# A change to a kernel

A Trainium2 kernel in Tile for eight cores. Each change is traced through the code before it is run; then its result is given, and at the end why.

## The inputs

From the reference program:

~~~python
D_MODEL = 1024
BATCH = 1
SEQ = 512
DEPTH = 1
DEC_BATCH = 1
DEC_SEQ = 512
PAST_LEN = 128
GRID_W = 64
HEAD_DIM = 64
N_Q_HEADS = 8
N_KV_HEADS = 2
Q_GROUP = N_Q_HEADS // N_KV_HEADS
ATTN_W = N_Q_HEADS * HEAD_DIM
KV_W = N_KV_HEADS * HEAD_DIM
LRU_W = D_MODEL - ATTN_W
LRU_BLOCKS = 8
LRU_BLOCK_DIM = LRU_W // LRU_BLOCKS
CONV_W = 4
LRU_C = 8.0
N_EXPERTS = 16
EXPERT_CAPACITY_FACTOR = 2
D_EXPERT = D_MODEL
Q_BLOCK = 128
ROPE_THETA = 10000.0
EPS = 1e-6
IN_W = ATTN_W + 2 * KV_W + 2 * LRU_W
kernel_name = "hybrid_gqa_rglru_ec_moe_encoder"
_drawn_inputs = setup_float32
def setup_float32(seed: int = 0) -> dict:
    key = jax.random.key(0)
    ks = jax.random.split(key, 20)
    f32 = jnp.float32
    nrm = lambda k, shape, s: jax.random.normal(k, shape, f32) * s
    u = jax.random.uniform(ks[12], (DEPTH, 2, LRU_W), f32, minval=0.9, maxval=0.999)
    a_base = u ** (1.0 / LRU_C)
    lam = jnp.log(a_base) - jnp.log1p(-a_base)
    return {
        "x_prompt": nrm(ks[0], (BATCH, SEQ, D_MODEL), 1.0),
        "x_sample": nrm(ks[1], (DEC_BATCH, DEC_SEQ, D_MODEL), 1.0),
        "norm1_g": 1.0 + nrm(ks[2], (DEPTH, D_MODEL), 0.02),
        "w_in": nrm(ks[3], (DEPTH, D_MODEL, IN_W), D_MODEL ** -0.5),
        "q_norm_g": 1.0 + nrm(ks[4], (DEPTH, HEAD_DIM), 0.02),
        "k_norm_g": 1.0 + nrm(ks[5], (DEPTH, HEAD_DIM), 0.02),
        "conv_w": nrm(ks[6], (DEPTH, CONV_W, LRU_W), CONV_W ** -0.5),
        "conv_b": nrm(ks[7], (DEPTH, LRU_W), 0.02),
        "lru_w_r": nrm(ks[8], (DEPTH, 2, LRU_BLOCKS, LRU_BLOCK_DIM, LRU_BLOCK_DIM), LRU_BLOCK_DIM ** -0.5),
        "lru_b_r": nrm(ks[9], (DEPTH, 2, LRU_W), 0.02),
        "lru_w_i": nrm(ks[10], (DEPTH, 2, LRU_BLOCKS, LRU_BLOCK_DIM, LRU_BLOCK_DIM), LRU_BLOCK_DIM ** -0.5),
        "lru_b_i": nrm(ks[11], (DEPTH, 2, LRU_W), 0.02),
        "lru_lambda": lam,
        "w_out": nrm(ks[13], (DEPTH, D_MODEL, D_MODEL), D_MODEL ** -0.5),
        "norm2_g": 1.0 + nrm(ks[14], (DEPTH, D_MODEL), 0.02),
        "router_w": nrm(ks[15], (DEPTH, D_MODEL, N_EXPERTS), D_MODEL ** -0.5),
        "exp_w_gate": nrm(ks[16], (DEPTH, N_EXPERTS, D_MODEL, D_EXPERT), D_MODEL ** -0.5),
        "exp_w_up": nrm(ks[17], (DEPTH, N_EXPERTS, D_MODEL, D_EXPERT), D_MODEL ** -0.5),
        "exp_w_down": nrm(ks[18], (DEPTH, N_EXPERTS, D_EXPERT, D_MODEL), D_EXPERT ** -0.5),
    }
def setup_float32(seed=0):
    import zlib
    import numpy as np
    out = dict(_drawn_inputs(seed))
    spreads = {}
    factors = {'norm1_g': 3.412,
     'q_norm_g': 8.0,
     'k_norm_g': 8.0,
     'lru_b_r': 8.0,
     'lru_b_i': 7.82,
     'norm2_g': 3.828}
    for name, (base, spread) in spreads.items():
        noise = np.random.default_rng([zlib.crc32(name.encode()), seed]).standard_normal(out[name].shape)
        drawn = base * np.exp(spread * noise) if base else spread * noise
        out[name] = __import__('jax').numpy.asarray(drawn.astype(out[name].dtype))
    for name, factor in factors.items():
        out[name] = (out[name] * factor).astype(out[name].dtype)
    return out
def setup_inputs():
    return {k: jnp.asarray(v).astype(jnp.bfloat16) for k, v in setup_float32(0).items()}
~~~

## The kernel

This version passes the check below. Parts that the changes do not touch are left out, as marked.

~~~python
import numpy as np
import ml_dtypes
import concourse.bass as bass
from concourse import mybir
from concourse.replica_groups import get_cc_xor_peer_info
BF = mybir.dt.bfloat16
HF = mybir.dt.float16
F32 = mybir.dt.float32
AF = mybir.ActivationFunctionType
OP = mybir.AluOpType
AX = mybir.AxisListType
NARMS = 512
G8 = [list(range(8))]
EPS = 1e-6
def input_shard_spec():
    c4 = ("core_b", "hbm")
    c8 = ("core_a", "core_b", "hbm")
    return {
        "conv_w": (None, None, c4),
        "conv_b": (None, c4),
        "lru_w_r": (None, None, c4, None, None),
        "lru_b_r": (None, None, c4),
# ... lines 23 to 29 left out
def _tables():
    t = np.arange(512)
    row, col = (t // 64).astype(np.float32), (t % 64).astype(np.float32)
    inv = (10000.0 ** (-np.arange(0, 32, 2, dtype=np.float32) / 32)).astype(np.float32)
    ra, ca = row[:, None] * inv[None], col[:, None] * inv[None]
    C = np.concatenate([np.cos(ra), np.cos(ra), np.cos(ca), np.cos(ca)], 1)
    S = np.concatenate([-np.sin(ra), np.sin(ra), -np.sin(ca), np.sin(ca)], 1)
# ... lines 37 to 39 left out
    iota = np.tile(np.arange(1, 65, dtype=np.float32), (128, 1))
# ... lines 41 to 49 left out
def kernel(tc, ins, outs):
    nc = tc.nc
    V, A, T, P, S = nc.vector, nc.scalar, nc.tensor, nc.gpsimd, nc.sync
# ... lines 53 to 57 left out
    pid = S.partition_id()
    apid = A.partition_id()
# ... lines 60 to 62 left out
    with tc.sbuf_pool(name="wt", bufs=1) as wp, tc.sbuf_pool(name="per", bufs=1) as pp, \
            tc.psum_pool(name="ps", bufs=8) as psp:
        def ps(dt=F32, shape=(128, 512)):
            return psp.tile(list(shape), dt, tag="ps", name="ps")
        def coll(out, in_, pat, kind):
            with tc.collective(replica_groups=G8, shared_outs=[out], sems=1) as cc:
                (r,) = cc.sems
                inc = cc.remote_dma_broadcast_einops(out, in_, remote_sem=r, **{kind: pat})
                cc.wait_inc(r, inc, acquire=[out])
        def warm(rhs, n):
            w = ps()
            for _ in range(n):
                T.matmul(w[:, 0:rhs.shape[-1]], idb, rhs, start=True, stop=True)
        WG = [wp.tile([128, 8, 1024], BF, name=f"wg{e}") for e in range(2)]
        WU = [wp.tile([128, 8, 1024], BF, name=f"wu{e}") for e in range(2)]
        cf = pp.tile([128, 128], F32, name="cf")
        cb = pp.tile([128, 448], BF, name="cb")
        selb = pp.tile([48, 2, 128], BF, name="selb")
        idh = pp.tile([128, 128], HF, name="idh")
        idf = cf[:]
        idb, tri, oneb, iot = cb[:, 0:128], cb[:, 128:256], cb[:, 256:384], cb[:, 384:448]
        prm = pp.tile([128, 32], F32, name="prm")
        xo = pp.tile([128, 1024], BF, name="xo")
        xn = pp.tile([128, 1024], F32, name="xn")
        h2 = pp.tile([128, 1024], BF, name="h2")
        T3 = pp.tile([48, 8, 128], BF, name="T3")
        HB = pp.tile([128, 2, 8, 512], BF, name="HB")
        H2 = HB
        with tc.sbuf_pool(name="ph1", bufs=1) as p1:
            g2b = p1.tile([128, 1024], BF, name="g2b")
            wo = p1.tile([128, 8, 1024], BF, name="wo")
# ... lines 94 to 96 left out
            raw1 = p1.tile([8, 128], BF, name="raw1")
            P.dma_start(out=raw1[:], in_=ins["norm1_g"][0, :].rearrange("(k p) -> k p", p=128))
            xd = []
            def after_x(i, t):
                tc.add_manual_dep(i.ins, xd[t].ins.name, mybir.DependencyInfo(mybir.DependencyClass.Sync, mybir.DependencyReason.DATA), reason="x tile")
            lamc = p1.tile([128, 2], BF, name="lamc")
# ... lines 103 to 115 left out
            raw = p1.tile([32, 128], BF, name="raw")
# ... lines 117 to 123 left out
            gq = p1.tile([128, 2, 64], BF, name="gq")
            P.dma_start(out=gq[:, 0, :], in_=ins["q_norm_g"][:, :].to_broadcast([128, 64]))
            P.dma_start(out=gq[:, 1, :], in_=ins["k_norm_g"][:, :].to_broadcast([128, 64]))
            rope = p1.tile([128, 4, 2, 64], F32, name="rope")
            bd = p1.tile([128, 4, 128], BF, name="bd")
            P.memset(bd[:], 0.0)
            rwb = p1.tile([128, 8, 16], BF, name="rwb")
            def load_w(w, nm, e):
                for k in range(8):
                    for hh in range(2):
                        S.dma_start(out=w[:, k, hh * 512:(hh + 1) * 512],
                                    in_=ins[nm][0, e, k * 128:(k + 1) * 128, hh * 512:(hh + 1) * 512])
# ... lines 136 to 152 left out
            prm1 = p1.tile([128, 8], F32, name="prm1")
# ... lines 154 to 158 left out
            ss = p1.tile([128, 8], F32, name="ss")
            rs = p1.tile([128, 4], F32, name="rs")
            jk = p1.tile([128, 1024], BF, name="jk")
            jkv = p1.tile([128, 1024], BF, name="jkv")
            mhalf = pp.tile([128, 12], F32, name="mhalf")
# ... lines 164 to 174 left out
            epq = p1.tile([128, 4], F32, name="epq")
            V.tensor_scalar(epq[:], ss[:, 4:8], EPS, None, op0=OP.mult)
            xg = p1.tile([128, 8, 512], HF, tag="xg", name="xg")
            xl = p1.tile([128, 8, 512], HF, tag="xl", name="xl")
            xrp = ps()
            qps = [ps(), None]
            def tr(k):
                tp = ps(BF, (128, 512))
                for t in range(4):
                    i = T.transpose(tp[:, t * 128:(t + 1) * 128], xt[:, t, k * 128:(k + 1) * 128], idb)
                    after_x(i, t)
                with tc.issue_after(sqs[2].ins):
                    lx = A.activation(xg[:, k, :], tp[:], AF.Copy, scale=g1(k))
                V.scalar_tensor_tensor(xl[:, k, :], tp[:], g1(k), xg[:, k, :], op0=OP.mult, op1=OP.subtract)
                return lx
            def qkv(tt, k):
                qv = qps[tt][:].rearrange("p (t f) -> p t f", t=2)
                for u in range(2):
                    t = 2 * tt + u
                    T.matmul(qv[:, u, :], xg[:, k, t * 128:(t + 1) * 128], wa[:, k, 0:256], start=k == 0 and u == 0, stop=False, skip_group_check=True)
                for u in range(2):
                    t = 2 * tt + u
                    T.matmul(qv[:, u, 0:192], xl[:, k, t * 128:(t + 1) * 128], wa[:, k, 0:192], start=False, stop=k == 7, skip_group_check=True)
            RB = p1.tile([128, 512], F32, name="RB")
            rs3 = p1.tile([128, 3, 4], BF, name="rs3")
            rsr = p1.tile([128, 4], F32, name="rsr")
# ... lines 201 to 203 left out
            rsp = P.tensor_tensor(rs3[:, 2, :], rsr[:], rs3[:, 1, :], op=OP.subtract)
            def rowbc():
                rps = ps()
                for t in range(4):
                    for w in range(3):
                        T.matmul(rps[:, t * 128:(t + 1) * 128], rs3[:, w, t:t + 1].to_broadcast([128, 128]), idb, start=w == 0, stop=w == 2)
                A.activation(RB[:], rps[:], AF.Copy)
            hb = p1.tile([128, 4], F32, name="hb")
            def params():
                pt = ps(BF, (128, 32))
                T.transpose(pt[:], raw[:], idb[0:32, 0:32])
                V.tensor_copy(prm[:], pt[:])
                with tc.issue_after(rsp.ins):
                    P.tensor_scalar(hb[:], prm[:, 21:25], 0.5, None, op0=OP.mult)
            def xrm(k):
                T.matmul(xrp[:], wa[:, k, 256:384], xg[:, k, :], start=k == 0, stop=False)
                T.matmul(xrp[:], wa[:, k, 256:384], xl[:, k, :], start=False, stop=k == 7)
# ... lines 221 to 234 left out
            W2 = p1.tile([128, 2, 2, 16], BF, name="W2")
            w2f = p1.tile([128, 3, 16], F32, name="w2f")
            tT = HB[:, 0, 0:6, :].rearrange("p a b -> p (a b)").rearrange("p (d k f) -> p d k f", d=3, k=8)
            XL = pp.tile([128, 16], F32, name="XL")
            def w2_t(kd):
                for q in range(2):
                    tp = ps(BF, (128, 512))
                    for i in range(4):
                        k = 4 * q + i
                        if kd < 2:
                            src = wo[:, bass.ds(tpid % 4 + 4 * kd, 1), k * 128:(k + 1) * 128].rearrange("p o f -> p (o f)")
                        else:
                            src = xo[:, k * 128:(k + 1) * 128]
                        T.transpose(tp[:, i * 128:(i + 1) * 128], src, idb)
                    A.copy(tT[:, kd, 4 * q:4 * q + 4, :].rearrange("p a b -> p (a b)"), tp[:])
            def w2_m(kd):
                wp_ = ps()
                for k in range(8):
                    T.matmul(wp_[:, 0:32], tT[:, kd, k, :], rwh[:, k, :, :].rearrange("p a b -> p (a b)"), start=k == 0, stop=k == 7)
                A.activation(w2f[:, kd, :], wp_[:, 16:32], AF.Copy)
                if kd < 2:
                    V.tensor_tensor(w2f[:, kd, :], wp_[:, 0:16], w2f[:, kd, :], op=OP.add)
                    V.tensor_copy(W2[:, kd, 0, :], w2f[:, kd, :])
                    V.tensor_tensor(W2[:, kd, 1, :], w2f[:, kd, :], W2[:, kd, 0, :], op=OP.subtract)
                else:
                    V.tensor_tensor(XL[:], wp_[:, 0:16], w2f[:, kd, :], op=OP.add)
# ... lines 261 to 263 left out
            xr = p1.tile([128, 516], F32, name="xr")
# ... lines 265 to 267 left out
            qk32 = p1.tile([128, 4, 3, 64], F32, name="qk32")
            sq = p1.tile([128, 4, 3, 64], F32, tag="sq", name="sq")
            va = p1.tile([128, 4, 64], HF, name="va")
# ... lines 271 to 280 left out
            lamt = p1.tile([128, 12], F32, name="lamt")
            lam = lamc[:]
            V.tensor_scalar(lamt[:, 0:2], lam, -1.0, None, op0=OP.mult)
            V.tensor_tensor(lamt[:, 2:4], lam, lamt[:, 0:2], op=OP.min)
            with tc.issue_after(lx.ins):
                A.activation(lamt[:, 4:6], lamt[:, 2:4], AF.Exp)
            V.tensor_scalar(lamt[:, 6:8], lamt[:, 4:6], 1.0, None, op0=OP.add)
            A.activation(lamt[:, 8:10], lamt[:, 6:8], AF.Ln)
            V.tensor_scalar(lamt[:, 2:4], lamt[:, 6:8], -1.0, None, op0=OP.add)
            V.tensor_tensor(lamt[:, 4:6], lamt[:, 4:6], lamt[:, 2:4], op=OP.subtract)
            V.reciprocal(lamt[:, 6:8], lamt[:, 6:8])
            V.tensor_tensor(lamt[:, 4:6], lamt[:, 4:6], lamt[:, 6:8], op=OP.mult)
            V.tensor_tensor(lamt[:, 8:10], lamt[:, 8:10], lamt[:, 4:6], op=OP.add)
            V.tensor_scalar(lamt[:, 0:2], lamt[:, 0:2], 0.0, None, op0=OP.max)
            V.tensor_tensor(lamt[:, 8:10], lamt[:, 8:10], lamt[:, 0:2], op=OP.add)
            A.activation(lamt[:, 10:12], lamt[:, 8:10], AF.Tanh)
            s4 = p1.tile([128, 2], F32, name="s4")
            n4 = p1.tile([128, 2], F32, name="n4")
            V.tensor_scalar(s4[:], lamt[:, 8:10], 4.0, None, op0=OP.mult)
            V.tensor_scalar(n4[:], lamt[:, 8:10], -4.0, None, op0=OP.mult)
            cs = p1.tile([128, 4, 3, 64], F32, name="cs")
            sn = p1.tile([128, 4, 3, 64], F32, name="sn")
            gsw = p1.tile([128, 2, 2, 2, 16], BF, name="gsw")
            with tc.issue_after(rsp.ins):
                P.tensor_scalar(gq[:, 0, :], gq[:, 0, :], 0.125, None, op0=OP.mult)
            for qk in range(2):
                src = gq[:, qk, :].rearrange("p (a b c) -> p a b c", a=2, b=2)
                with tc.issue_after(rsp.ins):
                    P.tensor_copy(gsw[:, qk, :, 0, :], src[:, :, 1, :])
                    P.tensor_copy(gsw[:, qk, :, 1, :], src[:, :, 0, :])
            for j in (0, 2):
                qk = 0 if j < 2 else 1
                with tc.issue_after(rsp.ins):
                    P.tensor_tensor(cs[:, :, j, :], rope[:, :, 0, :], gq[:, qk, :].unsqueeze(1).to_broadcast([128, 4, 64]), op=OP.mult)
                P.tensor_tensor(sn[:, :, j, :], rope[:, :, 1, :],
# ... lines 316 to 318 left out
            rwg = p1.tile([128, 8, 16], F32, name="rwg")
            rwh = p1.tile([128, 8, 2, 16], BF, name="rwh")
# ... lines 321 to 323 left out
            xc = p1.tile([128, 512], F32, name="xc")
            V.tensor_scalar(xc[:], xr[:, 0:512], prm[:, 16:17], prm[:, 20:21], op0=OP.mult, op1=OP.add)
            for tap in range(1, 4):
                V.scalar_tensor_tensor(xc[:], xr[:, tap:tap + 512], prm[:, 16 + tap:17 + tap], xc[:], op0=OP.mult, op1=OP.add)
            s12 = p1.tile([128, 4, 3], F32, name="s12")
            rt = p1.tile([128, 4, 3, 64], F32, name="rt")
            qh = p1.tile([128, 4, 4, 2, 64], HF, name="qh")
            P.memset(qh[:, :, 3, 1, :], 0.0)
            swv = lambda ap: ap.rearrange("p t j (a b c) -> p (t j) a b c", a=2, b=2)
            def qkstat(tt):
                z = slice(2 * tt, 2 * tt + 2)
                for hf in range(2):
                    P.tensor_tensor(swv(rt[:, z])[:, :, :, hf, :], swv(qk32[:, z])[:, :, :, 1 - hf, :], swv(sn[:, z])[:, :, :, hf, :], op=OP.mult)
                V.tensor_reduce(s12[:, z, :], sq[:, z], axis=AX.X, op=OP.add)
                st = V.scalar_tensor_tensor(s12[:, z, :], s12[:, z, :], 1.0 / 64, epq[:, z].unsqueeze(2).to_broadcast([128, 2, 3]), op0=OP.mult, op1=OP.add)
                sf = s12[:, z, :].rearrange("p a b -> p (a b)")
                P.tensor_tensor(sf, sf, mhalf[:, 0:6], op=OP.pow)
                return st
            def qknorm(tt):
                z = slice(2 * tt, 2 * tt + 2)
                with tc.issue_after(st1.ins if tt else st0.ins):
                    V.tensor_tensor(qk32[:, z], qk32[:, z], cs[:, z], op=OP.mult)
                V.tensor_tensor(qk32[:, z], qk32[:, z], rt[:, z], op=OP.add)
                V.tensor_tensor(qk32[:, z], qk32[:, z], s12[:, z, :].unsqueeze(3).to_broadcast([128, 2, 3, 64]), op=OP.mult)
                A.activation(qh[:, z, 0:3, 0, :], qk32[:, z], AF.Copy)
                V.tensor_tensor(qh[:, z, 0:2, 1, :], qk32[:, z, 0:2, :], qh[:, z, 0:2, 0, :], op=OP.subtract)
                A.activation(qh[:, z, 2, 1, :], qh[:, z, 2, 0, :], AF.Copy)
                V.tensor_tensor(qh[:, z, 3, 0, :], qk32[:, z, 2, :], qh[:, z, 2, 0, :], op=OP.subtract)
            TH, AA, YY, HS = {}, [], [], []
            def gates(d):
                for j in range(2):
                    lp = ps()
                    T.matmul(lp[:], bd[:, 2 * j + d, :], xch[:], start=True, stop=False)
                    T.matmul(lp[:], bd[:, 2 * j + d, :], xcl[:], start=False, stop=True)
                    th = p1.tile([128, 512], F32, name=f"th{d}{j}")
                    A.activation(th[:], lp[:], AF.Tanh, bias=hb[:, 2 * j + d:2 * j + d + 1], scale=0.5)
                    TH[d, j] = th
            def decay(d):
                a = p1.tile([128, 512], F32, name=f"la{d}")
                y = p1.tile([128, 512], F32, name=f"ly{d}")
                a2 = p1.tile([128, 512], F32, tag=f"lq{d}", name=f"lq{d}")
                A.activation(a[:], TH[d, 0][:], AF.Exp, bias=n4[:, d:d + 1], scale=n4[:, d:d + 1])
                A.activation(y[:], TH[d, 0][:], AF.Tanh, bias=s4[:, d:d + 1], scale=s4[:, d:d + 1])
                P.tensor_tensor(a2[:], a[:], a[:], op=OP.mult)
                V.scalar_tensor_tensor(TH[d, 1][:], TH[d, 1][:], 1.0, xc[:], op0=OP.add, op1=OP.mult)
                V.scalar_tensor_tensor(y[:], a2[:], 1.0, y[:], op0=OP.add, op1=OP.mult)
                AA.append(a)
                YY.append(y)
            st0 = qkstat(0)
            st1 = qkstat(1)
            xch = p1.tile([128, 512], HF, name="xch")
            xcl = p1.tile([128, 512], HF, name="xcl")
            A.activation(xch[:], xc[:], AF.Copy)
            with tc.issue_after(st1.ins):
                V.tensor_tensor(xcl[:], xc[:], xch[:], op=OP.subtract)
            qknorm(0)
# ... lines 380 to 382 left out
            QT = [p1.tile([128, 512], HF, name=f"qT{j}") for j in range(4)]
            for j in (2, 0, 3, 1):
# ... lines 385 to 387 left out
                if j == 3:
                    A.activation(QT[j][:], tp[:], AF.Copy)
                else:
                    V.tensor_copy(QT[j][:], tp[:])
            KH, KL = QT[2], QT[3]
            PQ = p1.tile([128, 8, 512], HF, tag="xg", name="PQ")
            nm = p1.tile([128, 8], F32, name="nm")
            den = p1.tile([128, 8], F32, name="den")
            rden = p1.tile([128, 3, 8], BF, name="rden")
            rdf = p1.tile([128, 8], F32, name="rdf")
            RD = p1.tile([128, 512], F32, name="RD")
            SP, SX, PTS, PTC = {}, {}, {}, {}
            def scores(i):
                h, t = i // 4, i % 4
                sp = SP[i] = ps()
                q = slice(t * 128, (t + 1) * 128)
                T.matmul(sp[:], QT[h][:, q], KH[:], start=True, stop=False)
                T.matmul(sp[:], QT[h][0:64, q], KL[0:64, :], start=False, stop=True)
                V.tensor_reduce(nm[:, i:i + 1], sp[:], axis=AX.X, op=OP.max, negate=True)
            def soft(i):
                SX[i] = A.activation(PQ[:, i, :], SP[i][:], AF.Exp, bias=nm[:, i:i + 1], accum_out=den[:, i:i + 1])
            def ptr(i):
                tp = ps(HF, (128, 512))
                for kt in range(4):
                    i_ = T.transpose(tp[:, kt * 128:(kt + 1) * 128], PQ[:, i, kt * 128:(kt + 1) * 128], idh[:])
                pt_ = PTS[i] = p1.tile([128, 512], HF, tag="pt_", bufs=4, name="pt_")
                if i > 5:
                    A.activation(pt_[:], tp[:], AF.Copy)
                else:
                    PTC[i] = V.tensor_copy(pt_[:], tp[:])
                return i_
            def pv(i):
                h, t = i // 4, i % 4
                hr, q = slice(h * 64, (h + 1) * 64), slice(t * 128, (t + 1) * 128)
                for kt in range(4):
                    i_ = T.matmul(ot[hr, q], va[:, kt, :], PTS[i][:, kt * 128:(kt + 1) * 128], start=kt == 0, stop=kt == 3, skip_group_check=True)
                return i_
            def rdiv(i0, i1):
                z = slice(i0, i1)
                V.reciprocal(rdf[:, z], den[:, z])
                V.tensor_copy(rden[:, 0, z], rdf[:, z])
                return V.tensor_tensor(rden[:, 1, z], rdf[:, z], rden[:, 0, z], op=OP.subtract)
            def rowden(i0, i1):
                for i in range(i0, i1):
                    h, t = i // 4, i % 4
                    hr, q = slice(h * 64, (h + 1) * 64), slice(t * 128, (t + 1) * 128)
                    for w in range(2):
                        i_ = T.matmul(rp[hr, q], rden[:, w, i:i + 1].to_broadcast([128, 64]), idb, start=w == 0, stop=w == 1, skip_group_check=True)
                return i_
            gu = p1.tile([128, 512], F32, name="gu")
            g3 = p1.tile([128, 512], F32, name="g3")
# ... lines 439 to 448 left out
            A.activation(g3[:], gu[:], AF.Square)
            P.tensor_scalar(g3[:], g3[:], 0.044715, 1.0, op0=OP.mult, op1=OP.add)
            P.tensor_tensor(g3[:], g3[:], gu[:], op=OP.mult)
            w2_m(0)
# ... lines 453 to 456 left out
            gth = A.activation(g3[:], g3[:], AF.Tanh, scale=0.7978845608028654)
            with tc.issue_after(gth.ins):
                A.activation(YY[0][:], YY[0][:], AF.Sqrt, scale=0.0625)
                sq1 = A.activation(YY[1][:], YY[1][:], AF.Sqrt, scale=0.0625)
# ... lines 461 to 468 left out
            for d in range(2):
                (P if d else V).tensor_tensor(YY[d][:], YY[d][:], TH[d, 1][:], op=OP.mult)
            P.tensor_scalar(g3[:], g3[:], 1.0, None, op0=OP.add)
            P.tensor_tensor(gu[:], g3[:], gu[:], op=OP.mult)
            with tc.issue_after(sq1.ins):
                for i in range(4, 8):
                    soft(i)
            M = p1.tile([128, 2, 4, 2, 128], HF, tag="xl", name="M")
            Ml = p1.tile([128, 2, 4, 128], HF, name="Ml")
            v4 = lambda ap: ap.rearrange("p (a b) -> p a b", a=4)
            def scan(d):
                a, y = AA[d], YY[d]
                h = p1.tile([128, 512], F32, tag=f"lq{d}", name=f"lh{d}")
                if d == 0:
                    V.tensor_tensor_scan(h[:], a[:], y[:], 0.0, op0=OP.mult, op1=OP.add)
                else:
                    V.tensor_tensor_scan(h[:, ::-1], a[:, ::-1], y[:, ::-1], 0.0, op0=OP.mult, op1=OP.add)
                HS.append(h)
            scan(0)
            pv(3)
            rowden(0, 4)
            ptr(4)
            ptr(5)
            with tc.issue_after(PTC[4].ins):
                scan(1)
            ptr(6)
            pv(4)
            rd = rdiv(4, 8)
            t7 = ptr(7)
            with tc.issue_after(t7.ins):
                pv(5)
                rw = rowden(4, 8)
            A.activation(RD[:], rp[:], AF.Copy)
            with tc.issue_after(rw.ins):
                pv(6)
                pl7 = pv(7)
            with tc.issue_after(pl7.ins):
                warm(KH[:], 6)
            with tc.issue_after(rd.ins):
                V.tensor_tensor(HS[0][:], HS[0][:], HS[1][:], op=OP.add)
            mh = V.tensor_tensor(M[:, 0, :, 1, :], v4(HS[0][:]), v4(gu[:]), op=OP.mult)
            with tc.issue_after(mh.ins):
                V.tensor_tensor(M[:, 0, :, 0, :], v4(ot[:]), v4(RD[:]), op=OP.mult)
            V.tensor_copy(M[:, 1, :, 1, :], M[:, 0, :, 1, :])
            mc = V.tensor_copy(M[:, 1, :, 0, :], M[:, 0, :, 0, :])
            MR = HB[:, 1, 0:4, :].rearrange("p a b -> p (a b)").bitcast(HF).rearrange("p (r f) -> p r f", r=8)
            PR = p1.tile([128, 8, 16], F32, name="PR")
            ctx = tc.collective(replica_groups=G8, shared_outs=[MR, PR[:]], sems=2)
            cc = ctx.__enter__()
            inc0 = cc.remote_dma_broadcast_einops(MR, M[:].rearrange("p g c k n -> p (g c) (k n)"), remote_sem=cc.sems[0], rearrange="R p S f -> S p R f")
            P.tensor_tensor(HS[1][:], HS[0][:], gu[:], op=OP.mult)
            with tc.issue_after(mc.ins):
                V.tensor_tensor(Ml[:, 1, :, :], v4(HS[1][:]), M[:, 0, :, 1, :], op=OP.subtract)
            V.tensor_tensor(RD[:], ot[:], RD[:], op=OP.mult)
            V.tensor_tensor(Ml[:, 0, :, :], v4(RD[:]), M[:, 0, :, 0, :], op=OP.subtract)
            pl = ps()
            plv = pl[:, 0:64].rearrange("p (t e) -> p t e", t=4)
            first = True
            for t in range(4):
                for kd in range(2):
                    for (lh, w) in ((M[:, 0, t, kd, :], 0), (M[:, 0, t, kd, :], 1), (Ml[:, kd, t, :], 0)):
                        T.matmul(plv[:, t, :], lh, W2[:, kd, w, :], start=first, stop=t == 3, skip_group_check=True)
                        first = False
            PL = p1.tile([128, 2, 4, 16], F32, name="PL")
            V.tensor_copy(PL[:, 0, :, :], plv)
            A.activation(PL[:, 1, :, :], plv, AF.Copy)
            inc1 = cc.remote_dma_broadcast_einops(PR[:], PL[:].rearrange("p g c e -> p (g c) e"), remote_sem=cc.sems[1], rearrange="R p S f -> S p R f")
            warm(KH[:], 4)
            w2_t(2)
            w2_m(2)
            warm(KH[:], 2)
            cc.wait_inc(cc.sems[0], inc0, acquire=[MR])
            wlast = cc.wait_inc(cc.sems[1], inc1, acquire=[PR[:]])
            ctx.__exit__(None, None, None)
            ss2 = pp.tile([128, 6], F32, name="ss2")
            lg = pp.tile([128, 16], F32, name="lg")
            sm = pp.tile([128, 4], F32, name="sm")
            tg = (tpid // 4) * 4
            V.tensor_reduce(lg[:], PR[:, bass.ds((vpid // 4) * 4, 4), :].rearrange("p r e -> p e r"), axis=AX.X, op=OP.add)
            V.tensor_tensor(lg[:], lg[:], XL[:], op=OP.add)
            V.tensor_reduce(sm[:, 0:1], lg[:], axis=AX.X, op=OP.max, negate=True)
            for hf in range(2):
                yp = ps()
                for j in range(8):
                    lh = MR[:, bass.ds(tg + (j % 4), 1), (j // 4) * 128:(j // 4 + 1) * 128].rearrange("p o f -> p (o f)")
                    T.matmul(yp[:], lh, wo[:, j, hf * 512:(hf + 1) * 512], start=j == 0, stop=j == 7)
                V.tensor_tensor(xn[:, hf * 512:(hf + 1) * 512], yp[:], xo[:, hf * 512:(hf + 1) * 512], op=OP.add)
                A.activation(jk[:, 0:512], xn[:, hf * 512:(hf + 1) * 512], AF.Square, accum_out=ss2[:, hf:hf + 1])
            V.tensor_scalar(ss2[:, 0:1], ss2[:, 0:1], 1.0 / 1024, EPS, op0=OP.mult, op1=OP.add)
            V.scalar_tensor_tensor(ss2[:, 2:3], ss2[:, 1:2], 1.0 / 1024, ss2[:, 0:1], op0=OP.mult, op1=OP.add)
            with tc.issue_after(wlast.ins):
                P.tensor_tensor(ss2[:, 3:4], ss2[:, 2:3], mhalf[:, 0:1], op=OP.pow)
            rs2 = ss2[:, 3:4]
            V.tensor_scalar(ss2[:, 4:5], rs2, sm[:, 0:1], None, op0=OP.mult)
            A.activation(lg[:], lg[:], AF.Exp, scale=rs2, bias=ss2[:, 4:5], accum_out=sm[:, 1:2])
            V.reciprocal(sm[:, 2:3], sm[:, 1:2])
            a3 = pp.tile([128, 48], BF, name="a3")
            rem = pp.tile([128, 16], F32, name="rem")
            V.tensor_scalar(a3[:, 0:16], lg[:], sm[:, 2:3], None, op0=OP.mult)
            V.tensor_scalar(lg[:], lg[:], sm[:, 2:3], None, op0=OP.mult)
            V.tensor_tensor(a3[:, 16:32], lg[:], a3[:, 0:16], op=OP.subtract)
            V.tensor_tensor(rem[:], lg[:], a3[:, 0:16], op=OP.subtract)
            V.tensor_tensor(a3[:, 32:48], rem[:], a3[:, 16:32], op=OP.subtract)
            tp = ps(BF, (48, 128))
            T.transpose(tp[:], a3[:], idb)
            t3 = pp.tile([48, 128], BF, name="t3")
            lt3 = V.tensor_copy(t3[:], tp[:])
            with tc.collective(replica_groups=G8, shared_outs=[T3[:], H2[:]], sems=3) as cc:
                inc0 = cc.remote_dma_broadcast_einops(T3[:], t3[:], remote_sem=cc.sems[0], repeat="R p f -> S p R f")
                with tc.issue_after(lt3.ins):
                    V.scalar_tensor_tensor(h2[:], xn[:], rs2, g2b[:], op0=OP.mult, op1=OP.mult)
                incs = [cc.remote_dma_broadcast_einops(H2[:, q, :, :], h2[:, q * 512:(q + 1) * 512], remote_sem=cc.sems[1 + q], repeat="R p f -> S p R f") for q in range(2)]
                cc.wait_inc(cc.sems[0], inc0, acquire=[T3[:]])
                for q in range(2):
                    cc.wait_inc(cc.sems[1 + q], incs[q], acquire=[H2[:, q, :, :]])
        with tc.sbuf_pool(name="ph2", bufs=1) as p2:
            WD = [p2.tile([128, 8, 1024], BF, name=f"wd{e}") for e in range(2)]
            for e in range(2):
                load_w(WD[e], "exp_w_down", e)
            XR = p2.tile([128, 8, 128], F32, name="XR")
            ap_ = ps()
            for R in range(8):
                T.matmul(ap_[:, 2 * R:2 * R + 2], T3[:, R, :], selb[:, :, 0], start=R == 0, stop=R == 7, skip_group_check=True)
            at = p2.tile([128, 16], F32, name="at")
            V.tensor_copy(at[:], ap_[:, 0:16])
            ath = p2.tile([128, 16], HF, name="ath")
            V.tensor_copy(ath[:], at[:])
            cps = ps()
            first = True
            BS = {}
            for b in range(2):
                for el in range(2):
                    bp = ps()
                    T.matmul(bp[:], selb[:, el, :], T3[:, 4 * b:4 * b + 4, :].rearrange("p a b -> p (a b)"), start=True, stop=True)
                    BS[b, el] = p2.tile([128, 512], F32, tag="bs", bufs=4, name="bs")
                    A.activation(BS[b, el][:], bp[:], AF.Copy)
            for b in range(2):
                for el in range(2):
                    bs = BS[b, el]
                    G = p2.tile([128, 4, 512], BF, tag="G", bufs=2, name="G")
                    for t in range(4):
                        i = 2 * (4 * b + t) + el
                        V.tensor_scalar(G[:, t, :], bs[:], at[:, i:i + 1], None, op0=OP.is_lt)
                    for t in range(4):
                        for jt in range(4):
                            j = 2 * (4 * b + jt) + el
                            T.matmul(cps[:, j:j + 1], G[:, t, jt * 128:(jt + 1) * 128], oneb[:, 0:1], start=first, stop=t == 3, skip_group_check=True)
                            first = False
                    warm(G[:, 3, :], 2)
            mk = p2.tile([128, 2, 4, 2], BF, name="mk")
            mkv = mk[:].rearrange("p b t e -> p (b t e)")
            V.tensor_scalar(mkv, cps[:, 0:16], 63.5, None, op0=OP.is_lt)
            pos = ps()
            posv = pos[:, 0:16].rearrange("p (b t e) -> p b t e", b=2, t=4)
            T.matmul(pos[:, 0:16], tri, mkv, start=True, stop=False, skip_group_check=True)
            for dd in range(1, 4):
                T.matmul(posv[:, :, dd:4, :], oneb, mk[:, :, 0:4 - dd, :], start=False, stop=dd == 3, skip_group_check=True)
            warm(G[:, 3, :], 3)
            pm = p2.tile([128, 2, 4, 2], BF, name="pm")
            V.tensor_tensor(pm[:].rearrange("p b t e -> p (b t e)"), pos[:, 0:16], mkv, op=OP.mult)
            oh = p2.tile([128, 4, 2, 2, 64], BF, name="oh")
            for b in range(2):
                V.tensor_tensor(oh[:, :, :, b, :].rearrange("p t e s -> p (t e) s"), iot.unsqueeze(1).to_broadcast([128, 8, 64]),
                                pm[:, b, :, :].rearrange("p t e -> p (t e)").unsqueeze(2).to_broadcast([128, 8, 64]), op=OP.is_equal)
            xsT = p2.tile([128, 8, 2, 2, 64], BF, name="xsT")
            for q in range(2):
                for b in range(2):
                    gp_ = ps()
                    for k in range(4):
                        for t in range(4):
                            T.matmul(gp_[:, k * 128:(k + 1) * 128], H2[:, q, 4 * b + t, k * 128:(k + 1) * 128],
                                     oh[:, t, :, b, :], start=t == 0, stop=t == 3)
                    src = gp_[:].rearrange("p (k e s) -> p k e s", k=4, e=2)
                    if b == 0:
                        V.tensor_copy(xsT[:, 4 * q:4 * q + 4, :, b, :], src)
                    else:
                        A.activation(xsT[:, 4 * q:4 * q + 4, :, b, :], src, AF.Copy)
            gt = p2.tile([128, 2], F32, name="gt")
            PT = p2.tile([128, 4, 2, 128], BF, name="PT")
            PA = p2.tile([128, 8, 4, 2, 128], BF, name="PA")
            def side():
                gps = ps()
                for el in range(2):
                    for b in range(2):
                        for t in range(4):
                            T.matmul(gps[b * 64:(b + 1) * 64, el:el + 1], oh[:, t, el, b, :], ath[:, 2 * (4 * b + t) + el:2 * (4 * b + t) + el + 1],
                                     start=t == 0, stop=t == 3, skip_group_check=True)
                    V.tensor_scalar(gt[:, el:el + 1], gps[:, el:el + 1], 0.5, None, op0=OP.mult)
                for q in range(2):
                    tp = ps(BF, (128, 512))
                    for i in range(4):
                        T.transpose(tp[:, i * 128:(i + 1) * 128], oh[:, 2 * q + i // 2, i % 2, :, :].rearrange("p b s -> p (b s)"), idb)
                    V.tensor_copy(PT[:, 2 * q:2 * q + 2, :, :].rearrange("p t e n -> p (t e n)"), tp[:])
                coll(PA[:].rearrange("p r t e n -> p r (t e n)"), PT[:].rearrange("p t e n -> p (t e n)"), "R p f -> S p R f", "repeat")
                coll(XR[:], xn[:].rearrange("p (s f) -> p s f", s=8), "R p S f -> S p R f", "rearrange")
            YR = []
            def gate_up(e, q, hid):
                gpp, upp = ps(), ps()
                for (w, dst) in ((WG, gpp), (WU, upp)):
                    for f in range(4):
                        ff = 4 * q + f
                        for k in range(8):
                            T.matmul(dst[:, f * 128:(f + 1) * 128], w[e][:, k, ff * 128:(ff + 1) * 128],
                                     xsT[:, k, e, :, :].rearrange("p b s -> p (b s)"), start=k == 0, stop=k == 7)
                tn = p2.tile([128, 512], F32, tag="tn", bufs=1, name="tn")
                A.activation(tn[:], gpp[:], AF.Tanh, scale=0.5)
                V.scalar_tensor_tensor(tn[:], tn[:], 1.0, gpp[:], op0=OP.add, op1=OP.mult)
                V.tensor_tensor(hid[:, 4 * q:4 * q + 4, :].rearrange("p a b -> p (a b)"), tn[:], upp[:], op=OP.mult)
            def down(e, hid):
                ys = p2.tile([128, 1024], BF, tag="ys", bufs=2, name="ys")
                for hf in range(2):
                    dp = ps()
                    for f in range(8):
                        T.matmul(dp[:], hid[:, f, :], WD[e][:, f, hf * 512:(hf + 1) * 512], start=f == 0, stop=f == 7)
                    if hf == 0:
                        A.activation(ys[:, 0:512], dp[:], AF.Copy, scale=gt[:, e:e + 1])
                    else:
                        V.tensor_scalar(ys[:, 512:1024], dp[:], gt[:, e:e + 1], None, op0=OP.mult)
                yr = p2.tile([128, 8, 128], BF, name=f"yr{e}")
                coll(yr[:], ys[:].rearrange("p (s f) -> p s f", s=8), "R p S f -> S p R f", "rearrange")
                YR.append(yr)
            hids = [p2.tile([128, 8, 128], BF, name=f"hid{e}") for e in range(2)]
            gate_up(0, 0, hids[0])
            side()
            gate_up(0, 1, hids[0])
            gate_up(1, 0, hids[1])
            down(0, hids[0])
            gate_up(1, 1, hids[1])
            cp = [ps(), ps()]
            def comb(e, t):
                for R in range(8):
                    for b in range(2):
                        r = slice(b * 64, (b + 1) * 64)
                        T.matmul(cp[b][:, t * 128:(t + 1) * 128], PA[r, R, t, e, :], YR[e][r, R, :],
                                 start=e == 0 and R == 0 and t == 0, stop=e == 1 and R == 7, skip_group_check=True)
            for t in range(4):
                comb(0, t)
            down(1, hids[1])
            warm(hids[1][:, 4:8, :].rearrange("p a b -> p (a b)"), 7)
            FO = HB[:].rearrange("p a b c -> p (a b c)").rearrange("p (t b r f) -> p t b r f", t=4, b=2, r=8)
            with tc.collective(replica_groups=G8, shared_outs=[FO], sems=4) as cc:
                for t in range(4):
                    comb(1, t)
                    for b in range(2):
                        V.tensor_tensor(FO[:, t, b, 0, :], cp[b][:, t * 128:(t + 1) * 128], XR[:, 4 * b + t, :], op=OP.add)
                    for arm in tc.SwitchCoreId([mybir.EngineType.Pool], n=NARMS):
                        rank = arm.logical % 8
                        if rank:
                            to = get_cc_xor_peer_info(arm.logical, rank, node_id_4=arm.node_id_4)
                            for b in range(2):
                                cc.remote_dma(FO[:, t, b, rank, :], FO[:, t, b, 0, :], remote_sem=cc.sems[t], pid=to.peer_pid, routing_id=to.peer_routing_id, dma_engine_mask=to.peer_dma_mask)
                        else:
                            inc = sum(bin(get_cc_xor_peer_info(arm.logical + r, r, node_id_4=arm.node_id_4).peer_dma_mask).count("1") for r in range(1, 8))
                            if t == 0:
                                cc.wait_entry_barrier(synchronizes=[FO])
                            cc.wait_inc(cc.sems[t], 2 * inc, acquire=[FO[:, t, :, :, :]])
                    S.dma_start(out=outs[0][0, t * 128:(t + 1) * 128, :], in_=FO[:, t, 0, :, :].rearrange("p r f -> p (r f)"), cond=pid == 0)
                    A.dma_start(out=outs[1][0, t * 128:(t + 1) * 128, :], in_=FO[:, t, 1, :, :].rearrange("p r f -> p (r f)"), cond=apid == 0)
~~~

## The check

Each version is built for the chip and then run in the instruction-level simulator with its race detector on. The run must end, and the outputs must be finite and agree with the reference within bounds. A version can fail by a data race, a semaphore race, a deadlock, NaN or inf, wrong values, a read of memory that it has not written, or a refusal by the build. The simulator fills memory that was never written with NaN and refuses most reads of bytes that still belong to an earlier tile. Tile gives a tile its slot at its first write; tiles of one tag take their slots in the order in which the code first writes them, while other ready work may be reordered; a deadlock over slots is found when the kernel is built.

## Change 1, to the kernel above

~~~diff
--- before.py
+++ after.py
@@ -585,7 +585,7 @@
             WD = [p2.tile([128, 8, 1024], BF, name=f"wd{e}") for e in range(2)]
             for e in range(2):
                 load_w(WD[e], "exp_w_down", e)
-            XR = p2.tile([128, 8, 128], F32, name="XR")
+            XR = p2.tile([128, 2, 8, 64], F32, name="XR")
             ap_ = ps()
             for R in range(8):
                 T.matmul(ap_[:, 2 * R:2 * R + 2], T3[:, R, :], selb[:, :, 0], start=R == 0, stop=R == 7, skip_group_check=True)
@@ -646,6 +646,12 @@
             gt = p2.tile([128, 2], F32, name="gt")
             PT = p2.tile([128, 4, 2, 128], BF, name="PT")
             PA = p2.tile([128, 8, 4, 2, 128], BF, name="PA")
+            def slices(dst, src):
+                with tc.collective(replica_groups=G8, shared_outs=[dst[:, h, :, :] for h in range(2)], sems=2) as cc:
+                    incs = [cc.remote_dma_broadcast_einops(dst[:, h, :, :], src(h).rearrange("p (s f) -> p s f", s=8), remote_sem=cc.sems[h],
+                                                           rearrange="R p S f -> S p R f") for h in range(2)]
+                    for h in range(2):
+                        cc.wait_inc(cc.sems[h], incs[h], acquire=[dst[:, h, :, :]])
             def side():
                 gps = ps()
                 for el in range(2):
@@ -660,7 +666,7 @@
                         T.transpose(tp[:, i * 128:(i + 1) * 128], oh[:, 2 * q + i // 2, i % 2, :, :].rearrange("p b s -> p (b s)"), idb)
                     V.tensor_copy(PT[:, 2 * q:2 * q + 2, :, :].rearrange("p t e n -> p (t e n)"), tp[:])
                 coll(PA[:].rearrange("p r t e n -> p r (t e n)"), PT[:].rearrange("p t e n -> p (t e n)"), "R p f -> S p R f", "repeat")
-                coll(XR[:], xn[:].rearrange("p (s f) -> p s f", s=8), "R p S f -> S p R f", "rearrange")
+                slices(XR, lambda h: xn[:, h * 512:(h + 1) * 512])
             YR = []
             def gate_up(e, q, hid):
                 gpp, upp = ps(), ps()
@@ -676,7 +682,9 @@
                 V.tensor_tensor(hid[:, 4 * q:4 * q + 4, :].rearrange("p a b -> p (a b)"), tn[:], upp[:], op=OP.mult)
             def down(e, hid):
                 ys = p2.tile([128, 1024], BF, tag="ys", bufs=2, name="ys")
-                for hf in range(2):
+                yr = p2.tile([128, 2, 8, 64], BF, name=f"yr{e}")
+                YR.append(yr)
+                def half(hf):
                     dp = ps()
                     for f in range(8):
                         T.matmul(dp[:], hid[:, f, :], WD[e][:, f, hf * 512:(hf + 1) * 512], start=f == 0, stop=f == 7)
@@ -684,9 +692,8 @@
                         A.activation(ys[:, 0:512], dp[:], AF.Copy, scale=gt[:, e:e + 1])
                     else:
                         V.tensor_scalar(ys[:, 512:1024], dp[:], gt[:, e:e + 1], None, op0=OP.mult)
-                yr = p2.tile([128, 8, 128], BF, name=f"yr{e}")
-                coll(yr[:], ys[:].rearrange("p (s f) -> p s f", s=8), "R p S f -> S p R f", "rearrange")
-                YR.append(yr)
+                    return ys[:, hf * 512:(hf + 1) * 512]
+                slices(yr, half)
             hids = [p2.tile([128, 8, 128], BF, name=f"hid{e}") for e in range(2)]
             gate_up(0, 0, hids[0])
             side()
@@ -695,32 +702,40 @@
             down(0, hids[0])
             gate_up(1, 1, hids[1])
             cp = [ps(), ps()]
-            def comb(e, t):
-                for R in range(8):
-                    for b in range(2):
-                        r = slice(b * 64, (b + 1) * 64)
-                        T.matmul(cp[b][:, t * 128:(t + 1) * 128], PA[r, R, t, e, :], YR[e][r, R, :],
-                                 start=e == 0 and R == 0 and t == 0, stop=e == 1 and R == 7, skip_group_check=True)
-            for t in range(4):
-                comb(0, t)
+            def comb(e, h, t):
+                for b in range(2):
+                    r = slice(b * 64, (b + 1) * 64)
+                    z = slice((2 * t + b) * 64, (2 * t + b + 1) * 64)
+                    for R in range(8):
+                        T.matmul(cp[h][:, z], PA[r, R, t, e, :], YR[e][r, h, R, :],
+                                 start=e == 0 and R == 0 and t == 0 and b == 0, stop=e == 1 and R == 7, skip_group_check=True)
+            for h in range(2):
+                for t in range(4):
+                    comb(0, h, t)
             down(1, hids[1])
-            warm(hids[1][:, 4:8, :].rearrange("p a b -> p (a b)"), 7)
-            FO = HB[:].rearrange("p a b c -> p (a b c)").rearrange("p (t b r f) -> p t b r f", t=4, b=2, r=8)
+            FO = HB[:].rearrange("p a b c -> p (a b c)").rearrange("p (t b h r f) -> p t b h r f", t=4, b=2, h=2, r=8)
             with tc.collective(replica_groups=G8, shared_outs=[FO], sems=4) as cc:
-                for t in range(4):
-                    comb(1, t)
-                    for b in range(2):
-                        V.tensor_tensor(FO[:, t, b, 0, :], cp[b][:, t * 128:(t + 1) * 128], XR[:, 4 * b + t, :], op=OP.add)
-                    for arm in tc.SwitchCoreId([mybir.EngineType.Pool], n=NARMS):
-                        rank = arm.logical % 8
-                        if rank:
-                            to = get_cc_xor_peer_info(arm.logical, rank, node_id_4=arm.node_id_4)
-                            for b in range(2):
-                                cc.remote_dma(FO[:, t, b, rank, :], FO[:, t, b, 0, :], remote_sem=cc.sems[t], pid=to.peer_pid, routing_id=to.peer_routing_id, dma_engine_mask=to.peer_dma_mask)
-                        else:
-                            inc = sum(bin(get_cc_xor_peer_info(arm.logical + r, r, node_id_4=arm.node_id_4).peer_dma_mask).count("1") for r in range(1, 8))
-                            if t == 0:
-                                cc.wait_entry_barrier(synchronizes=[FO])
-                            cc.wait_inc(cc.sems[t], 2 * inc, acquire=[FO[:, t, :, :, :]])
-                    S.dma_start(out=outs[0][0, t * 128:(t + 1) * 128, :], in_=FO[:, t, 0, :, :].rearrange("p r f -> p (r f)"), cond=pid == 0)
-                    A.dma_start(out=outs[1][0, t * 128:(t + 1) * 128, :], in_=FO[:, t, 1, :, :].rearrange("p r f -> p (r f)"), cond=apid == 0)
+                for h in range(2):
+                    for u in range(2):
+                        sem = cc.sems[2 * h + u]
+                        ts = (2 * u, 2 * u + 1)
+                        for t in ts:
+                            comb(1, h, t)
+                        for b in range(2):
+                            V.tensor_tensor(FO[:, 2 * u:2 * u + 2, b, h, 0, :], cp[h][:].rearrange("p (t b f) -> p t b f", t=4, b=2)[:, 2 * u:2 * u + 2, b, :],
+                                            XR[:, h, 4 * b + 2 * u:4 * b + 2 * u + 2, :], op=OP.add)
+                        for arm in tc.SwitchCoreId([mybir.EngineType.Pool], n=NARMS):
+                            rank = arm.logical % 8
+                            if rank:
+                                to = get_cc_xor_peer_info(arm.logical, rank, node_id_4=arm.node_id_4)
+                                for t in ts:
+                                    for b in range(2):
+                                        cc.remote_dma(FO[:, t, b, h, rank, :], FO[:, t, b, h, 0, :], remote_sem=sem, pid=to.peer_pid, routing_id=to.peer_routing_id, dma_engine_mask=to.peer_dma_mask)
+                            else:
+                                inc = sum(bin(get_cc_xor_peer_info(arm.logical + r, r, node_id_4=arm.node_id_4).peer_dma_mask).count("1") for r in range(1, 8))
+                                if h == 0 and u == 0:
+                                    cc.wait_entry_barrier(synchronizes=[FO])
+                                cc.wait_inc(sem, 4 * inc, acquire=[FO[:, 2 * u:2 * u + 2, :, h, :, :]])
+                        for t in ts:
+                            S.dma_start(out=outs[0][0, t * 128:(t + 1) * 128, h * 512:(h + 1) * 512], in_=FO[:, t, 0, h, :, :].rearrange("p r f -> p (r f)"), cond=pid == 0)
+                            A.dma_start(out=outs[1][0, t * 128:(t + 1) * 128, h * 512:(h + 1) * 512], in_=FO[:, t, 1, h, :, :].rearrange("p r f -> p (r f)"), cond=apid == 0)
~~~

### Trace

1. The diff in order.
 - `XR` goes from `[128, 8, 128]` to `[128, 2, 8, 64]` F32; the byte count is the same.
 - `slices(dst, src)` is new: one collective with two sems and two shared outs, one per half `h`.
 - `side()` fills `XR` through `slices`, from 512-column halves of `xn`.
 - `down` allocates `yr` as `[128, 2, 8, 64]` BF first, and sends each 512-column half of `ys` when it is ready.
 - `comb(e, h, t)` writes `cp[h][:, z]`, with z 64 columns wide at `(2 * t + b) * 64`. Formerly `cp[b]` took 128 columns at `t * 128`.
 - The `warm(hids[1]...)` call is removed.
 - `FO` becomes `(t b h r f)` with f=64. The last collective loops over `h` and `u` with sem `2 * h + u`, and the output DMAs write 512-column halves.

2. Layout of the slices. For half h, `rearrange("p (s f) -> p s f", s=8)` of 512 columns gives f=64, so core s receives columns h·512 + s·64 to +63 from every core R at `dst[:, h, R, :]`. This holds for `XR` and `yr` alike, so the residual and the expert sum cover the same columns. The first reads of `YR[e][r, h, R, :]` and `XR[:, h, ...]` name bytes released by `acquire=[dst[:, h, :, :]]`. Both halves are sent and both waited for, so no byte stays unwritten.

3. `down` calls `half(0)` and `half(1)` inside the list that builds `incs`. Each makes eight matmuls into a fresh `dp`, then fills `ys[:, 0:512]` by ScalarE or `ys[:, 512:1024]` by VectorE, and returns exactly that slice as the broadcast source. `YR.append(yr)` only stores the handle early; `comb(0, ...)` comes after `down(0, ...)` in the code. Sem h is raised only by broadcast h and waited for with `incs[h]`. The two increments cannot meet each other's wait.

4. `FO` size: 4·2·2·8·64 = 8192 elements per partition, and `HB` holds 2·8·512 = 8192. The view fits. The output row `FO[:, t, 0, h, :, :]` gives r·64 + f, stored at `h * 512`, hence column h·512 + r·64 + f. That agrees with step 2, because slot `rank` on core 0 holds the slice of the core with that rank.

5. Final semaphores. For h=0, u=0 the sem is 0 and `ts` is (0, 1). Each core with nonzero rank sends 2 values of t × 2 values of b = 4 DMAs on it, and rank 0 waits for `4 * inc`, where `inc` sums the mask bits of seven peers. For h=1, u=1 the sem is 3, `ts` is (2, 3), and the count is the same. Four sems are declared and each is used for one (h, u). The entry barrier stands before the first wait, at `h == 0 and u == 0`. The counts agree.

6. The final add: for u=1, b=1, the output `FO[:, 2:4, 1, h, 0, :]` is [128, 2, 64]. The `cp[h]` view with t=4, b=2, f=64 sliced `[:, 2:4, 1, :]` is [128, 2, 64]. `XR[:, h, 6:8, :]` is [128, 2, 64]. The columns are (2t+b)·64, which is what `z` writes, and the source core index is 4b+t. Only one input is in PSUM. Shapes and engine access are legal.

7. Accumulation flags in `comb`. In bank `cp[0]` the first matmul is e=0, t=0, b=0, R=0 with start=True, which clears the whole bank's bits. The next group, t=0, b=1, R=0, has start=False, finds its 64 columns clear and overwrites. A middle trip, t=2, b=0, uses columns 256:320, and the last, t=3, b=1, uses 448:512. With e=1 nothing starts again, so the values add to the e=0 sums. `cp[1]` gets its own start. The arithmetic is right if the writes land one at a time.

8. Do they land one at a time? The operands are `PA[r, R, t, e, :]` and `YR[e][r, h, R, :]` with `r = slice(b * 64, (b + 1) * 64)`. For b=0 they lie on partitions 0 to 63, for b=1 on 64 to 127. Each matmul has K=64 and takes its row position from the start partition: row tile 0 or row tile 64. The output covers all 128 partitions, so it touches all four quadrants.

9. Before the change, `cp[b]` gave each row tile its own bank: b=0 wrote only `cp[0]`, b=1 only `cp[1]`. After it, `cp[h]` takes both. With h=0, t=0: eight matmuls from row tile 0 into columns 0:64, then eight from row tile 64 into columns 64:128 of the same bank, then row tile 0 again at 128:192 for t=1. This alternates up to t=3, and again for e=1.

10. Does anything separate the neighbours b=0, R=7 and b=1, R=0? Both are TensorE instructions on one queue, with no VectorE or ScalarE step between them and no semaphore. The Trainium skill's page PSUM — Partial Sum Buffer says that different row tiles may not access one PSUM bank at the same time and that software must synchronise them. It adds that two such writes into one bank and quadrant raise a collision, with silently wrong sums at very small widths. Its TensorE: Matmul & The Clock Gate page says that matmuls on distinct row groups run concurrently, starting about 4 ns apart. In-order completion does not help, since their streaming overlaps. Disjoint columns do not help either, because the hazard goes by bank and quadrant.

11. Does Tile add the missing wait? Its bank tracker serialises two different engines on a bank, but two TensorE instructions get queue order only, which is insufficient across row tiles. `skip_group_check=True` concerns the accumulation groups and adds no order. The suspicion stands: the b=0 and b=1 writes to `cp[h]` are unordered within the bank.

12. Is the same pattern present elsewhere? `scores` uses K=128 and then `QT[h][0:64, q]`, whose partial tile always starts at row 0. `gps[b * 64:(b + 1) * 64, ...]` varies the column position with K=128. The T3 matmuls have K=48 from row 0. Only the new `comb` mixes row tile 0 and row tile 64 in one bank.

13. Remaining places. The removed `warm` fed no later read and carried no wait. The tag `ps` keeps its order: `cp[0]`, then `cp[1]`, are first written in `comb(0, ...)`, before `down(1, ...)` takes its `dp`. VectorE reading `cp[h]` at u=0 while u=1 matmuls follow is a pair of two engines on one tile, which Tile serialises.

14. Weighing: layout, counts, flags and semaphores close. The row-tile conflict in `cp[h]` arises from adjacent instructions on every schedule, first in `comb(0, 0, 0)`. The forecast is a PSUM bank conflict reported as a data race; what remains in doubt is whether the check models concurrency between row tiles.

Verdict before the run: it fails with a data race (chance of passing: 13 in 100).

### Result

The version failed with a data race.

~~~text
concourse.bass_interp.WorkerRaceCondition: Worker process crashed during simulation: 1 (exit code 1), 3 (exit code 1), 5 (exit code 1), 7 (exit code 1), 8 (exit code 1)
Worker 1 raised bass_rust.PsumBankConflict: PSUM bank conflict (core 0): PE WRITE(ps_1584) and the earlier PE WRITE(ps_1584) both use PSUM bank 2, partitions 0-31, and nothing orders them: the earlier instruction is PE instruction #1656 and engine PE is only synchronized with PE instructions through #1496. PSUM collision: two Tensor Engine matmuls from different row tiles (stationary operands at SBUF partitions 0 and 64, tiling mode 64x128) write the same PSUM bank quadrant (partitions 0-127 and 0-127) without ordering. The PE array runs different row tiles of one tiling mode concurrently; on  [cut]
Prior Instruction I-1593 :  PE Matmult out=[dt.float32@ps_1584_set:[[512, 128], [1, 64]]] in=[dt.bfloat16@yr0_1487_set+448:[[1024, 64], [1, 64]], dt.bfloat16@PA_1232_set+7168:[[8192, 64], [1, 128]]] start_tensor_calc=False stop_tensor_calc=False tile_size=(64, 128) tile_position=(0, 0) ldweights=False  layer=timed_kernel
Current Instruction I-1594 :  PE Matmult out=[dt.float32@ps_1584_set+64:[[512, 128], [1, 64]]] in=[dt.bfloat16@yr0_1487_set+65536:[[1024, 64], [1, 64]], dt.bfloat16@PA_1232_set+524288:[[8192, 64], [1, 128]]] start_tensor_calc=False stop_tensor_calc=False tile_size=(64, 128) tile_position=(64, 0) ldweights=False  layer=timed_kernel
Prior Instruction Traceback:
File "kernel.py", line 714, in kernel
comb(0, h, t)
File "kernel.py", line 710, in comb
T.matmul(cp[h][:, z], PA[r, R, t, e, :], YR[e][r, h, R, :],
~~~

## Trying a fix

Steps 9 to 11 found this fault: I-1593 at tile_position (0, 0) and I-1594 at (64, 0) are the b=0 and b=1 writes of `comb` to `ps_1584`, bank 2. A repair must give each pair of h and b its own bank.

~~~diff
--- before.py
+++ after.py
@@ -702,12 +702,12 @@
             down(0, hids[0])
             gate_up(1, 1, hids[1])
-            cp = [ps(), ps()]
+            cp = [ps() for _ in range(4)]
             def comb(e, h, t):
                 for b in range(2):
                     r = slice(b * 64, (b + 1) * 64)
-                    z = slice((2 * t + b) * 64, (2 * t + b + 1) * 64)
+                    z = slice(t * 64, (t + 1) * 64)
                     for R in range(8):
-                        T.matmul(cp[h][:, z], PA[r, R, t, e, :], YR[e][r, h, R, :],
-                                 start=e == 0 and R == 0 and t == 0 and b == 0, stop=e == 1 and R == 7, skip_group_check=True)
+                        T.matmul(cp[2 * h + b][:, z], PA[r, R, t, e, :], YR[e][r, h, R, :],
+                                 start=e == 0 and R == 0 and t == 0, stop=e == 1 and R == 7, skip_group_check=True)
             for h in range(2):
                 for t in range(4):
@@ -723,5 +723,5 @@
                             comb(1, h, t)
                         for b in range(2):
-                            V.tensor_tensor(FO[:, 2 * u:2 * u + 2, b, h, 0, :], cp[h][:].rearrange("p (t b f) -> p t b f", t=4, b=2)[:, 2 * u:2 * u + 2, b, :],
+                            V.tensor_tensor(FO[:, 2 * u:2 * u + 2, b, h, 0, :], cp[2 * h + b][:, 0:256].rearrange("p (t f) -> p t f", t=4)[:, 2 * u:2 * u + 2, :],
                                             XR[:, h, 4 * b + 2 * u:4 * b + 2 * u + 2, :], op=OP.add)
                         for arm in tc.SwitchCoreId([mybir.EngineType.Pool], n=NARMS):
~~~

Each of the four tiles now sees one row tile only, and its first matmul clears its own bank. Four of eight `ps` slots stay held, which leaves four for the two `dp` tiles of `down(1, ...)`; first writes follow the order 0 to 3, so no slot deadlock is expected. The add reads 2 by 64 columns, as before. The remaining risk is a fault in the split collectives that the conflict hid, but their counts close. Chance of passing: 85 in 100.

The patched version passed the check.

The run confirms the patch: it passed, though the patched version was not run on a chip. The patch cures the fault and adds no order between the matmuls. It holds four PSUM banks where the change held two, with 256 of 512 columns used in each. "A repair must give each pair of h and b its own bank" asks too much: one bank for each `b`, shared by both `h`, is enough. The printed code shows no other place to mend.

## Why change 1 failed

The rule is on the skill page PSUM — Partial Sum Buffer: different row tiles may not write one PSUM bank and quadrant at once, and software must order them. Before the change `cp[b]` protected these lines, with one bank per row tile.

The fault is expected on a chip too: for such writes the page measured `PSUM_COLLISION`, status 1004, at four or more fp32 columns per matmul, and here there are 64. The failing version has not been run on a chip.

The trace in hindsight. Steps 8 to 11 decided it and hold: two row tiles, one bank, adjacent matmuls with queue order only. The message names the pair of step 10, at the first change of row tile in `comb(0, 0, 0)`. The result settles the doubt left in step 14: the check does model concurrency between row tiles. Step 12's search covers only the printed lines. The trace named no second fault, and the patched version showed none.

To carry over. When a change regroups matmuls whose operands start at different partitions (here 0 and 64), check that no two row tiles of one tiling mode write one PSUM bank and quadrant without a wait or an explicit drain between them. Neither disjoint columns nor TensorE queue order separates them; a bank for each row tile does.
